# Reordering of the product schedules (FIRST1 and FIRST2) in the Winograd-style MLP

A Trainium2 kernel in Tile, reviewed for correctness before it was run.

## The reference

~~~python
import jax, jax.numpy as jnp
from jax import lax
import numpy as np
D_MODEL = 1024
BATCH = 1
SEQ = 128
DEPTH = 1
DEC_BATCH = 1
DEC_SEQ = 512
PAST_LEN = 128
GRID_W = 64
HEAD_DIM = 64
A_HEADS = 8
A_KV_HEADS = 2
B_HEADS = 8
A_WIDTH = A_HEADS * HEAD_DIM
A_KV_WIDTH = A_KV_HEADS * HEAD_DIM
B_WIDTH = B_HEADS * HEAD_DIM
D_FF = 4 * D_MODEL
WIN_H = 8
WIN_W = 16
Q_BLOCK = 128
ROPE_BASE = 10000.0
ROPE_PAIRS = HEAD_DIM // 4
RMS_EPS = 1e-6
N_MOD = 6
IN_SPLITS = (A_WIDTH, A_KV_WIDTH, A_KV_WIDTH, B_WIDTH, B_WIDTH, B_WIDTH, D_MODEL, D_MODEL)
IN_WIDTH = sum(IN_SPLITS)
SPLIT_POINTS = tuple(int(i) for i in np.cumsum(IN_SPLITS)[:-1])
NEG_INF = -1e30
kernel_name = 'hybrid_dit_gqa_natten_prefix_step'
def _rmsnorm(x, g):
    xf = x.astype(jnp.float32)
    inv = lax.rsqrt(jnp.mean(xf * xf, axis=-1, keepdims=True) + RMS_EPS)
    return (xf * inv).astype(x.dtype) * g
def _modulation(cvec, w_mod, b_mod):
    m = jax.nn.silu(cvec) @ w_mod + b_mod
    return jnp.split(m[:, None, :], N_MOD, axis=-1)
def _axial_rope_tables(t):
    pos = jnp.arange(t, dtype=jnp.int32)
    row = (pos // GRID_W).astype(jnp.float32)
    col = (pos % GRID_W).astype(jnp.float32)
    inv = ROPE_BASE ** (-jnp.arange(ROPE_PAIRS, dtype=jnp.float32) / ROPE_PAIRS)
    ang_r = row[:, None] * inv
    ang_c = col[:, None] * inv
    return jnp.cos(ang_r), jnp.sin(ang_r), jnp.cos(ang_c), jnp.sin(ang_c)
def _rot(x, cos, sin):
    cos = cos[None, :, None, :].astype(x.dtype)
    sin = sin[None, :, None, :].astype(x.dtype)
    x1, x2 = x[..., :ROPE_PAIRS], x[..., ROPE_PAIRS:]
    return jnp.concatenate([x1 * cos - x2 * sin, x1 * sin + x2 * cos], axis=-1)
def _axial_rope(x, tables):
    cr, sr, cc, sc = tables
    half = HEAD_DIM // 2
    return jnp.concatenate([_rot(x[..., :half], cr, sr), _rot(x[..., half:], cc, sc)], axis=-1)
def _block_attention(q, k, v):
    b, t, h, dh = q.shape
    kv = k.shape[2]
    rep = h // kv
    nb = t // Q_BLOCK
    qb = q.reshape(b, nb, Q_BLOCK, kv, rep, dh).transpose(1, 0, 2, 3, 4, 5)
    scale = dh ** -0.5
    def one(qblk):
        s = jnp.einsum('bqgrd,bkgd->bgrqk', qblk, k).astype(jnp.float32) * scale
        p = jax.nn.softmax(s, axis=-1).astype(v.dtype)
        return jnp.einsum('bgrqk,bkgd->bqgrd', p, v)
    o = lax.map(one, qb)
    return o.transpose(1, 0, 2, 3, 4, 5).reshape(b, t, h * dh)
def _neighbourhood_attention(q, k, v, ctx_k, ctx_v, rel_bias):
    b, t, h, dh = q.shape
    rows = t // GRID_W
    wh = min(WIN_H, rows)
    ww = WIN_W
    scale = dh ** -0.5
    qg = q.reshape(b, rows, GRID_W, h, dh)
    kg = k.reshape(b, rows, GRID_W, h, dh)
    vg = v.reshape(b, rows, GRID_W, h, dh)
    col = jnp.arange(GRID_W, dtype=jnp.int32)
    cstart = jnp.clip(col - ww // 2, 0, GRID_W - ww)
    col_mask = (col[None, :] >= cstart[:, None]) & (col[None, :] < cstart[:, None] + ww)
    dc_idx = jnp.clip(col[None, :] - col[:, None] + WIN_W - 1, 0, 2 * WIN_W - 2)
    n_loc = wh * GRID_W
    def row_block(r):
        rs = jnp.clip(r - wh // 2, 0, rows - wh)
        kr = lax.dynamic_slice_in_dim(kg, rs, wh, axis=1)
        vr = lax.dynamic_slice_in_dim(vg, rs, wh, axis=1)
        qr = lax.dynamic_index_in_dim(qg, r, axis=1, keepdims=False)
        s_loc = jnp.einsum('bqhd,bnkhd->bhqnk', qr, kr).astype(jnp.float32) * scale
        dr_idx = rs + jnp.arange(wh, dtype=jnp.int32) - r + WIN_H - 1
        bias = rel_bias[:, dr_idx[None, :, None], dc_idx[:, None, :]].astype(jnp.float32)
        s_loc = jnp.where(col_mask[:, None, :], s_loc + bias[None], NEG_INF).reshape(b, h, GRID_W, n_loc)
        s_ctx = jnp.einsum('bqhd,bkhd->bhqk', qr, ctx_k).astype(jnp.float32) * scale
        p = jax.nn.softmax(jnp.concatenate([s_loc, s_ctx], axis=-1), axis=-1).astype(v.dtype)
        o = jnp.einsum('bhqn,bnhd->bqhd', p[..., :n_loc], vr.reshape(b, n_loc, h, dh))
        return o + jnp.einsum('bhqk,bkhd->bqhd', p[..., n_loc:], ctx_v)
    o = lax.map(row_block, jnp.arange(rows, dtype=jnp.int32))
    return o.transpose(1, 0, 2, 3, 4).reshape(b, t, h * dh)
def _mixer_inputs(h, w_in, q_norm_g, k_norm_g):
    b, t, _ = h.shape
    aq, ak, av, bq, bk, bv, ga, gb = jnp.split(h @ w_in, SPLIT_POINTS, axis=-1)
    aq = _rmsnorm(aq.reshape(b, t, A_HEADS, HEAD_DIM), q_norm_g)
    ak = _rmsnorm(ak.reshape(b, t, A_KV_HEADS, HEAD_DIM), k_norm_g)
    av = av.reshape(b, t, A_KV_HEADS, HEAD_DIM)
    bq = bq.reshape(b, t, B_HEADS, HEAD_DIM)
    bk = bk.reshape(b, t, B_HEADS, HEAD_DIM)
    bv = bv.reshape(b, t, B_HEADS, HEAD_DIM)
    return aq, ak, av, bq, bk, bv, ga, gb
def _merge(a_o, b_o, ga, gb, w_br_a, w_br_b, w_out):
    m = jax.nn.sigmoid(ga) * (a_o @ w_br_a) + jax.nn.sigmoid(gb) * (b_o @ w_br_b)
    return m @ w_out
def _mlp(h, w_mlp_in, w_mlp_out):
    return jnp.square(jax.nn.relu(h @ w_mlp_in)) @ w_mlp_out
def _context_layer(x, c_ctx, lp):
    (w_mod, b_mod, n1, n2, w_in, qg, kg, nat_bias, w_br_a, w_br_b, w_out, w1, w2) = lp
    sh1, sc1, g1, sh2, sc2, g2 = _modulation(c_ctx[None, :], w_mod, b_mod)
    h = _rmsnorm(x, n1) * (1 + sc1) + sh1
    aq, ak, av, bq, bk, bv, ga, gb = _mixer_inputs(h, w_in, qg, kg)
    a_o = _block_attention(aq, ak, av)
    b_o = _block_attention(bq, bk, bv)
    x = x + g1 * _merge(a_o, b_o, ga, gb, w_br_a, w_br_b, w_out)
    h2 = _rmsnorm(x, n2) * (1 + sc2) + sh2
    x = x + g2 * _mlp(h2, w1, w2)
    return x, (ak, av, bk, bv)
def _latent_layer(x, c, ctx_ak, ctx_av, ctx_bk, ctx_bv, lp):
    (w_mod, b_mod, n1, n2, w_in, qg, kg, nat_bias, w_br_a, w_br_b, w_out, w1, w2) = lp
    t = x.shape[1]
    sh1, sc1, g1, sh2, sc2, g2 = _modulation(c, w_mod, b_mod)
    h = _rmsnorm(x, n1) * (1 + sc1) + sh1
    aq, ak, av, bq, bk, bv, ga, gb = _mixer_inputs(h, w_in, qg, kg)
    tables = _axial_rope_tables(t)
    aq = _axial_rope(aq, tables)
    ak = _axial_rope(ak, tables)
    a_o = _block_attention(aq, jnp.concatenate([ctx_ak, ak], axis=1), jnp.concatenate([ctx_av, av], axis=1))
    b_o = _neighbourhood_attention(bq, bk, bv, ctx_bk, ctx_bv, nat_bias)
    x = x + g1 * _merge(a_o, b_o, ga, gb, w_br_a, w_br_b, w_out)
    h2 = _rmsnorm(x, n2) * (1 + sc2) + sh2
    return x + g2 * _mlp(h2, w1, w2)
def setup_inputs(seed: int = 0) -> dict:
    key = jax.random.key(seed)
    ks = jax.random.split(key, 24)
    nrm = jax.random.normal
    f32 = jnp.float32
    d = D_MODEL
    return {
        'x_prompt': nrm(ks[0], (BATCH, SEQ, d), f32),
        'x_sample': nrm(ks[1], (DEC_BATCH, DEC_SEQ, d), f32),
        'cache_a_k': nrm(ks[2], (DEC_BATCH, DEPTH, PAST_LEN, A_KV_HEADS, HEAD_DIM), f32),
        'cache_a_v': nrm(ks[3], (DEC_BATCH, DEPTH, PAST_LEN, A_KV_HEADS, HEAD_DIM), f32),
        'cache_b_k': nrm(ks[4], (DEC_BATCH, DEPTH, PAST_LEN, B_HEADS, HEAD_DIM), f32),
        'cache_b_v': nrm(ks[5], (DEC_BATCH, DEPTH, PAST_LEN, B_HEADS, HEAD_DIM), f32),
        'c': nrm(ks[6], (DEC_BATCH, d), f32),
        'c_ctx': nrm(ks[7], (d,), f32),
        'w_mod': nrm(ks[8], (DEPTH, d, N_MOD * d), f32) * (0.5 * d ** -0.5),
        'b_mod': nrm(ks[9], (DEPTH, N_MOD * d), f32) * 0.01,
        'norm1_g': 1.0 + 0.01 * nrm(ks[10], (DEPTH, d), f32),
        'norm2_g': 1.0 + 0.01 * nrm(ks[11], (DEPTH, d), f32),
        'w_in': nrm(ks[12], (DEPTH, d, IN_WIDTH), f32) * d ** -0.5,
        'q_norm_g': 1.0 + 0.01 * nrm(ks[13], (DEPTH, HEAD_DIM), f32),
        'k_norm_g': 1.0 + 0.01 * nrm(ks[14], (DEPTH, HEAD_DIM), f32),
        'nat_bias': nrm(ks[15], (DEPTH, B_HEADS, 2 * WIN_H - 1, 2 * WIN_W - 1), f32) * 0.1,
        'w_br_a': nrm(ks[16], (DEPTH, A_WIDTH, d), f32) * A_WIDTH ** -0.5,
        'w_br_b': nrm(ks[17], (DEPTH, B_WIDTH, d), f32) * B_WIDTH ** -0.5,
        'w_out': nrm(ks[18], (DEPTH, d, d), f32) * d ** -0.5,
        'w_mlp_in': nrm(ks[19], (DEPTH, d, D_FF), f32) * d ** -0.5,
        'w_mlp_out': nrm(ks[20], (DEPTH, D_FF, d), f32) * D_FF ** -0.5,
        'final_norm_g': 1.0 + 0.01 * nrm(ks[21], (d,), f32),
    }
def reference(x_prompt, x_sample, cache_a_k, cache_a_v, cache_b_k, cache_b_v, c, c_ctx,
              w_mod, b_mod, norm1_g, norm2_g, w_in, q_norm_g, k_norm_g, nat_bias,
              w_br_a, w_br_b, w_out, w_mlp_in, w_mlp_out, final_norm_g):
    xp = x_prompt
    xs = x_sample
    ak_l, av_l, bk_l, bv_l = [], [], [], []
    for l in range(DEPTH):
        lp = (w_mod[l], b_mod[l], norm1_g[l], norm2_g[l], w_in[l], q_norm_g[l], k_norm_g[l],
              nat_bias[l], w_br_a[l], w_br_b[l], w_out[l], w_mlp_in[l], w_mlp_out[l])
        xp, (ak, av, bk, bv) = _context_layer(xp, c_ctx, lp)
        ak_l.append(ak)
        av_l.append(av)
        bk_l.append(bk)
        bv_l.append(bv)
        xs = _latent_layer(xs, c, cache_a_k[:, l], cache_a_v[:, l], cache_b_k[:, l], cache_b_v[:, l], lp)
    y_prompt = _rmsnorm(xp, final_norm_g)
    y_sample = _rmsnorm(xs, final_norm_g)
    new_a_k = jnp.stack(ak_l, axis=1)
    new_a_v = jnp.stack(av_l, axis=1)
    new_b_k = jnp.stack(bk_l, axis=1)
    new_b_v = jnp.stack(bv_l, axis=1)
    return (y_prompt, y_sample, new_a_k, new_a_v, new_b_k, new_b_v)
_drawn_inputs = setup_inputs
def setup_inputs(seed=0):
    import zlib
    import numpy as np
    out = dict(_drawn_inputs(seed))
    spreads = {}
    factors = {'cache_a_k': 8.0,
     'cache_a_v': 8.0,
     'cache_b_k': 5.364,
     'cache_b_v': 4.339,
     'b_mod': 3.775,
     'norm1_g': 6.096,
     'norm2_g': 8.0,
     'q_norm_g': 8.0,
     'k_norm_g': 5.818,
     'nat_bias': 8.0,
     'final_norm_g': 5.519}
    for name, (base, spread) in spreads.items():
        noise = np.random.default_rng([zlib.crc32(name.encode()), seed]).standard_normal(out[name].shape)
        drawn = base * np.exp(spread * noise) if base else spread * noise
        out[name] = __import__('jax').numpy.asarray(drawn.astype(out[name].dtype))
    for name, factor in factors.items():
        out[name] = (out[name] * factor).astype(out[name].dtype)
    return out
~~~

## The kernel before

This version passed the check below.

Parts that the change does not touch are left out, as marked.

~~~python
import math
from contextlib import ExitStack
import numpy as np
import concourse.bass as bass
import concourse.tile as tile
from concourse import mybir
from concourse._compat import with_exitstack
F32 = mybir.dt.float32
F32R = mybir.dt.float32r
AF = mybir.ActivationFunctionType
OP = mybir.AluOpType
AX = mybir.AxisListType
P = 128
NT = 640
HT = 320
KT = 8
EPS = 1e-6
FIRST = (4, 0, 5)
AFILL = (21, 29, 1, 10, 2, 6, 3, 14, 22)
BFILL = (30, 11, 7, 15, 12, 8, 16, 13, 9, 17)
GATES = (21, 29, 22, 30)
STEP = {"pa": 2100, "pp": 2500}
UNIT = 440
WPO = 4
WP1 = 0
KPOOL = 0
QPOOL = 1
QB = 1
QO = 0
QD = 0
QG = 1
QM = 1
LASTO = (0, 2, 1)
NG = 2
MCOST = 1500
LAG = (0, 4)
MAN = (0,)
NSMALL = 348
QP = 2
Q0P = 0
RL = 1
OU = 1800
MG = 2
W2P = 2
WARM = (15, 3, 2, 5, 0, 0, 3)
NMS = 9
W0P = 0
WAH = (4, 6)
NST = 3
NB = 4
NU = 6
NR = 5
BLKPOOL = (("A12", "A22"), ())
AUTO = (0, 0)
LAG3 = 5
POW = 0
SQP = 0
LOTAIL = tuple(("S4", n) for n in range(4))
NSUM = (1, 2)
TP = 4
TQ = 2
P3 = 8
GPV = 1
LOACC = (("in", 21, 22), ("in", 29, 30), ("in", 20, 23), ("in", 25, 26), ("in", 28, 34), ("br", 0, 8))
FINP = ()
HALVES = (slice(0, HT), slice(HT, NT))
@with_exitstack
def trunk_layer(ctx: ExitStack, tc: tile.TileContext, xT, small_in, wmodA, wmodB, tabs, cacheK, cacheV, bias,
                w_in, w_br, w_out, w1, w2, yT, akT, avT, bkT, bvT):
    nc = tc.nc
    PE, ACT, DVE = nc.tensor, nc.scalar, nc.vector
    MISC = nc.gpsimd
    DQ = (nc.gpsimd, nc.sync, nc.scalar)
    cst = ctx.enter_context(tc.tile_pool(name="cst", bufs=1))
    sp = ctx.enter_context(tc.tile_pool(name="sp", bufs=1))
    wp = ctx.enter_context(tc.tile_pool(name="wp", bufs=1))
    hp_ = ctx.enter_context(tc.tile_pool(name="hp", bufs=1))
    banks = ExitStack()
    ctx.callback(banks.close)
    BANKS = {"pp": {"g": 2, "s": 3, "t": 2, "o": 1}, "pa": {"S": 2, "t": 2, "o": 1, "g": 1}}
    psum = {}
    def open_banks(kind, name):
        banks.close()
        psum["p"] = banks.enter_context(tc.tile_pool(name=name, bufs=1, space=bass.MemoryType.PSUM, reuse_waits="tile"))
# ... lines 85 to 89 left out
    def open_phase(name, nu):
        phase.close()
        cur["p"] = phase.enter_context(tc.tile_pool(name=name, bufs=1, reuse_waits="tile"))
        cur["nu"] = nu
        return cur["p"]
    def u(name, dt=F32):
        return cur["p"].tile([P, NT], dt, tag="u", bufs=cur["nu"], name=name)
    def h_pair(name):
        return tuple(hp_.tile([P, NT], F32R, tag="h", bufs=16, name=name + x) for x in "hl")
    def o_tile(name, dt=F32):
        return hp_.tile([P, NT], dt, tag="o", bufs=9, name=name)
    def v_tile(name):
        return cur["v"].tile([P, NT], F32R, tag="v", bufs=16, name=name)
    def tt_tile(name):
        return cur["p"].tile([P, NT], F32R, tag="tt", bufs=12, name=name)
    def small(name, n=2, bufs=24):
        return sp.tile([P, n], F32, tag=f"s{n}", bufs=bufs, name=name)
    def ps_(tag, name):
        return psum["p"].tile([P, 512], F32, tag=tag, bufs=psum["n"][tag], name=name)
    def ps_g():
        return ps_("g", "pg")
    def ps_2():
        return psum["p"].tile([P, 2, 512], F32, tag="S", bufs=2, name="pss")
# ... lines 113 to 122 left out
    pk = cst.tile([P, NSMALL], F32, name="pk")
# ... lines 124 to 128 left out
    ones = cst.tile([P, P], F32, name="ones")
    DVE.memset(ones, 1.0 / 1024.0)
    eps = cst.tile([P, 1], F32, name="eps")
    DVE.memset(eps, EPS)
    qg = cst.tile([P, 1], F32, name="qg")
    DVE.tensor_scalar(qg, qk_g[:, 0:1], 0.125, None, op0=OP.mult)
    MS, W0S = {}, {}
    def mod_load(f, qs=range(2)):
        for q in qs:
            st = p0.tile([P, 1024], F32, tag="ms", bufs=NMS, name="ms")
            nc.sync.dma_start(st, wmodA[f, :, q * 1024:(q + 1) * 1024])
            MS[f, q] = st
    def w0_load(q):
        for n in FIRST:
            W0S[n, q] = p0.tile([P, 256], F32, tag="ws", bufs=6, name="ws")
            nc.sync.dma_start(W0S[n, q], w_in[n][:, q * 256:(q + 1) * 256])
    xs = []
    def x_load(i):
        x = p0.tile([P, 2, NT], F32, tag="x2", bufs=4, name=f"x{i}")
# ... lines 148 to 156 left out
    sc_e = cst.tile([P, KT, 2], F32, name="sc_e")
    dr = ctx.enter_context(tc.tile_pool(name="dr", bufs=1, space=bass.MemoryType.DRAM))
    silu = dr.tile([2, KT, P], F32, name="silu")
    b1 = cst.tile([P, 48], F32, name="b1")
# ... lines 161 to 194 left out
    class Weights:
# ... lines 196 to 201 left out
        def feed(self):
            while self.nd < len(self.order) and self.busy < NST:
                key, src = self.order[self.nd]
                self.st[key] = st = wp.tile([P, KT, P], F32, tag="st", bufs=NST, name="wst")
# ... lines 206 to 208 left out
        def conv(self):
# ... lines 210 to 213 left out
            if key in EXTRA:
                self.extra = True
                hi, lo = (dp.tile([P, KT, P], F32R, tag="w4" + x, bufs=1, name="w4") for x in "hl")
            else:
                hi, lo = (wp.tile([P, KT, P], F32R, tag="w" + x, bufs=3, name="w" + x) for x in "hl")
# ... lines 219 to 253 left out
    OPS = []
    WPOOLSET = {("out", n) for n in range(WPO, KT)} | {("w1", n) for n in range(WP1)}
    EXTRA = {("out", 4), ("w1", 0)}
    LOSET = {(x, n) for x, a, b in LOACC for n in range(a, b) if x != "in" or n not in GATES[2:]}
    W = Weights()
# ... lines 259 to 272 left out
    SEGS = {0: ((slice(0, P), 0), (slice(P, HT), 1)), 1: ((slice(HT, NT), 1),),
# ... lines 274 to 290 left out
    W0 = [tuple(p0.tile([P, KT, P], F32R, tag="w0", bufs=6, name="w0") for _ in "hl") for _ in FIRST]
# ... lines 292 to 302 left out
    def mod_rows(f, eng=ACT):
        rows[f] = p0.tile([P, 256], F32, tag="mrow", bufs=2, name="mrow")
# ... lines 305 to 359 left out
    def silu_rows():
        t, r = p0.tile([P, 16], F32, name="silu_c"), p0.tile([P, P], F32, name="silu_r")
# ... lines 362 to 443 left out
    spill = [dr.tile([P, NT], F32, name=f"gate{n}") for n in GATES]
    cos, sin = (kp.tile([P, 512], F32, name=x) for x in ("cos", "sin"))
    nc.sync.dma_start(cos, tabs[0])
    nc.sync.dma_start(sin, tabs[1])
    cv = kp.tile([P, NT], F32, name="cv")
    nc.sync.dma_start(cv, cacheV)
    SHUF = [(i + 16) % 32 for i in range(32)]
    def r_(name, dt=F32):
        return kp.tile([P, 512], dt, tag="r", bufs=NR, name=name)
    def rf(name):
        return kp.tile([P, 512], F32, tag="rf", bufs=2, name=name)
    def qs_tile():
        return kp.tile([P, NT], F32R, tag="qs", bufs=6, name="qs")
    def kt_tile(name):
        return kp.tile([P, 896], F32R, tag="k", bufs=8, name=name)
# ... lines 459 to 489 left out
    def kr_tile():
        return kp.tile([P, 896], F32, tag="kr", bufs=1, name="kr")
# ... lines 492 to 507 left out
    def v_stack(raw, cvp, bank=ps_x):
        v = kp.tile([P, 6 * 256], F32R, tag="V", bufs=2, name="vst")
# ... lines 510 to 533 left out
    SUMS, RC = {}, {}
# ... lines 535 to 595 left out
    BQ = ((P, 320, 1, 320), (192, 384, 0, 0), (448, 384, 0, P), (576, 320, 1, 0))
    BP = (320, 0, 0, 0)
    KROWS = (((0, 192, 0), (192, HT, 320)), ((HT, 576, 448), (576, NT, 832)))
    VROWS = (((0, P, 0), (P, HT, 192)), ((HT, 576, 384), (576, NT, P)))
    BG = (((5, 0, (64, 0, 256, 128)),), ((2, 0, (192, 128)), (3, 1, (256, 0))), ((4, 2, (128, 0)), (1, None, ())))
    EDGE = [tuple(kp.tile([P, 256], F32R, name=f"e{x}{i}") for x in "hl") for i in range(2)]
# ... lines 602 to 604 left out
    class HeadB:
# ... lines 606 to 610 left out
        def prefetch(self):
            self.bt = [kp.tile([P, NT], F32, tag="bt", bufs=4, name="bt") for _ in range(2)]
# ... lines 613 to 714 left out
    AQ, BQS, BK, BV = {}, {}, {}, {}
    after = []
    AO = [None] * 4
    BO = [None] * 4
# ... lines 719 to 829 left out
    F = Filler()
# ... lines 831 to 846 left out
    AK = k_stack(k_split(kraw, NT + P), 1, NT + P, (DQ[1],) * 2)
# ... lines 848 to 913 left out
    cur["v"] = v_pool.enter_context(tc.tile_pool(name="v", bufs=1, side="right", reuse_waits="tile"))
    mod_pool = ExitStack()
    ctx.callback(mod_pool.close)
    dp = mod_pool.enter_context(tc.tile_pool(name="mods", bufs=1, reuse_waits="tile"))
    parts = cst.tile([P, 2, 32, 2], F32, name="parts")
    mods = parts[:, 0]
    MODS = [*range(8), *(8 * i + f for f in range(KT) for i in (1, 2)), *range(24, 32)]
# ... lines 921 to 927 left out
            DVE.tensor_mul(m, m, wide(gn[:, 1, n0 - 16:n1 - 16]))
        else:
            DVE.tensor_add(m, m, wide(bm[:, 16 + n0:16 + n1]))
    def late_mods():
        cb = [tt_tile("cb") for _ in range(4)]
        for i in range(2):
            for q in range(2):
                MISC.dma_start(r32(cb[2 * q + i][:, :512]),
                               silu[i, 4 * q:4 * q + 4].rearrange("k p -> (k p)").partition_broadcast(P))
        for n in MODS:
            st = dp.tile([P, 1024], F32, tag="ms", bufs=3, name="wmt")
            DQ[QM].dma_start(st, wmodB[n])
            for q in range(2):
                for i in range(2):
                    t = dp.tile([P, 512], F32, tag="mt", bufs=2, name="mt")
                    DVE.scalar_tensor_tensor(t, st[:, q * 512:(q + 1) * 512], 1.0, r32(cb[2 * q + i][:, :512]), op0=OP.mult,
                                             op1=OP.mult, accum_out=parts[:, q, n, i:i + 1])
                if q == 0:
                    yield
            if n in (7, 31):
                mods_done(n - 7, n + 1)
            elif 16 <= n < 24 and n % MG == MG - 1:
                mods_done(n - 8 - MG + 1, n - 8 + 1)
                mods_done(n - MG + 1, n + 1)
            yield
    lm = late_mods()
    lm_n = [0, 0]
    def mod_step(n=1):
        for _ in range(min(n, 64 - lm_n[0])):
            next(lm)
            lm_n[0] += 1
    def mod_pace(used, pe=3220):
        lm_n[1] = min(lm_n[1] + pe - used, 4000)
        while lm_n[1] > 0 and lm_n[0] < 64:
            mod_step()
            lm_n[1] -= MCOST
    def mod(chunk, f):
        return mods[:, 8 * chunk + f]
    def sigmoid(ps, s=None):
        s = s or u("sg")
        ACT.activation(s[:, :HT], ps, AF.Exp, scale=-1.0)
        ACT.activation(s[:, :HT], s[:, :HT], AF.Ln, bias=1.0)
        ACT.activation(s[:, :HT], s[:, :HT], AF.Exp, scale=-1.0)
        return s
    class Units:
        n = 0
        def ps(self):
            self.n += 1
            return (ps_g, ps_s, ps_t, ps_s, ps_g, ps_s, ps_t)[self.n % 7]()[:, :HT]
    un = Units()
    manual = ExitStack()
    ctx.callback(manual.close)
    if MAN:
        manual.enter_context(tc.manual_schedule(engines={(DVE.engine, ACT.engine, PE.engine)[i] for i in MAN}))
    AOS, BOS = [], []
    for j in range(4):
        for src, dst in ((AO[j], AOS), (BO[j], BOS)):
            d = (tt_tile("osh"), o_tile("osl", F32R))
            split(d, src)
            dst.append(d)
    M = []
    for n in range(KT):
        wa, wb = (None if g in GATES else W.get("in", g) for g in (18 + n, 26 + n))
        wr = W.get("br", n)
        m = (v_tile("mh"), v_tile("ml"))
        sg = {}
        for i, w in enumerate((wa, wb)):
            for h in range(2):
                if w is None:
                    s = u("sg")
                    MISC.dma_start(s[:, :HT], spill[GATES.index(18 + 8 * i + n)][:, HALVES[h]])
                    sg[i, h] = sigmoid(s[:, :HT], s)
                    continue
                ps = un.ps()
                gemm(ps, w, H1, h)
                sg[i, h] = sigmoid(ps)
            if w is not None:
                W.done()
                for h in range(2):
                    mod_pace(650)
        for h in range(2):
            sl = HALVES[h]
            for i, src in enumerate((AOS, BOS)):
                ps = un.ps()
                gemm(ps, wr, src, h, range(4 * i, 4 * i + 4))
                DVE.tensor_mul(sg[i, h][:, :HT], ps, sg[i, h][:, :HT])
            DVE.tensor_add(sg[0, h][:, :HT], sg[0, h][:, :HT], sg[1, h][:, :HT])
            ACT.activation(m[0][:, sl], sg[0, h][:, :HT], AF.Copy)
            DVE.tensor_sub(m[1][:, sl], sg[0, h][:, :HT], r32(m[0][:, sl]))
            mod_pace(2600 if n < KT - 1 else 5000)
        W.done()
        M.append(m)
    mod_step(16 - lm_n[0])
    def order(n, tail):
        a = [(i, h) for i in range(n - tail) for h in range(2)]
        return a + [(i, h) for h in range(2) for i in range(n - tail, n)]
    side = []
    def unit(w, x, h):
        ps = un.ps()
        flush_later()
        for k in range(KT):
            gemm_k(ps, w, x, h, k, k, k == 0, k == KT - 1)
            if k == 3 and side:
                side.pop(0)()
        if side:
            side.pop(0)()
        return ps
    def units(todo, x, late):
        bank = [un.ps() for _ in todo]
        for ks in (range(late), range(late, KT)):
            for ps, (w, h) in zip(bank, todo):
                for k in ks:
                    gemm_k(ps, w, x, h, k, k, k == 0, k == KT - 1)
                if side:
                    side.pop(0)()
        return bank
    def add_gated(n, ps, h, chunk):
        off = HALVES[h].start
        for sl, g in SEGS[h]:
            DVE.scalar_tensor_tensor(X1[n][:, sl], ps[:, sl.start - off:sl.stop - off], mod(chunk, n)[:, g:g + 1],
                                     X1[n][:, sl], op0=OP.mult, op1=OP.add)
    def norm_pieces(acc, last, rstd, h, apply):
        return [lambda: None] * LAG[h] + [lambda: rstd_half(acc, last, rstd, HALVES[h])] + [lambda f=f: apply(range(f, min(f + NG, KT)))
                                                     for f in range(0, KT, NG)]
    def norm2(fs, h):
        mod_step(16 + 4 * (fs.stop + -fs.stop % MG) - lm_n[0])
        modulate([(H2[f], X1[f], mod(2, f), mod(1, f)) for f in fs], rstd2, h)
    X1 = {}
    acc2, rstd2 = u("acc2"), u("rstd2")
    H2 = [h_pair(f"hh{f}") for f in range(KT)]
    Wt = {}
    for n, h in order(KT, 4):
        if n not in Wt:
            Wt[n] = W.get("out", n)
            X1[n] = o_tile(f"x1_{n}")
            nc.sync.dma_start(X1[n], xT[:, n, :])
        ps = unit(Wt[n], M, h)
        if h:
            W.done("out", n)
        add_gated(n, ps, h, 0)
        sq = sq_add(acc2, X1[n], n, HALVES[h])
        if n < KT - 4 or h == 0 and n < KT - 1:
            mod_pace(OU)
        elif n == KT - 1:
            side += norm_pieces(acc2, sq, rstd2, h, lambda fs, h=h: norm2(fs, h))
    def final(fs, sl):
        for f in fs:
            DVE.tensor_mul(X1[f][:, sl], X1[f][:, sl], rstd3[:, sl])
            (nc.sync, nc.scalar)[f % 2].dma_start(yT[:, f, sl], X1[f][:, sl])
    def relu2(dst, src, h):
        r, sl = u("rl"), HALVES[h]
        ACT.activation(r[:, :HT], src, AF.Relu)
        if RL:
            ACT.activation(r[:, :HT], r[:, :HT], AF.Square)
            ACT.activation(dst[0][:, sl], r[:, :HT], AF.Copy)
        else:
            ACT.activation(dst[0][:, sl], r[:, :HT], AF.Square)
        def rest():
            if not RL:
                DVE.tensor_mul(r[:, :HT], r[:, :HT], r[:, :HT])
            DVE.tensor_sub(dst[1][:, sl], r[:, :HT], r32(dst[0][:, sl]))
        flush_later(posts)
        posts.append(rest)
    T = [{}, {}, {}]
    L0, L1 = slice(0, HT), slice(HT, NT)
    def t_pieces(k):
        raw = {}
        def cut(dst, src, sl0, sl1):
            ACT.activation(dst[0][:, sl0], src, AF.Copy)
            later.append(lambda: DVE.tensor_sub(dst[1][:, sl1], src, r32(dst[0][:, sl0])))
        def p0():
            if k == 2:
                mod_step(64 - lm_n[0])
            for i in range(3):
                T[i][k] = tt_tile(f"t{i + 1}_{k}")
            for i in range(2):
                raw[i] = u("hr")
                DVE.tensor_add(raw[i], r32(H2[k + 4 * i][0]), r32(H2[k + 4 * i][1]))
            raw[2] = u("t12")
            DVE.tensor_sub(raw[2][:, L0], raw[0][:, L1], raw[0][:, L0])
            cut((T[0][k], T[0][k]), raw[2][:, L0], L0, L1)
        def p1():
            DVE.tensor_sub(raw[2][:, L1], raw[1][:, L1], raw[2][:, L0])
            cut((T[1][k], T[1][k]), raw[2][:, L1], L0, L1)
        def p2():
            DVE.tensor_sub(raw[0][:, L0], raw[1][:, L1], raw[0][:, L1])
            cut((T[2][k], T[2][k]), raw[0][:, L0], L0, L1)
        def p2b():
            t4[k] = tp2.get()
            DVE.tensor_sub(t4[k], raw[1][:, L0], raw[2][:, L1])
        def p3():
            cut(H2[k], t4[k], L1, L1)
            for t in H2[k + 4]:
                ACT.activation(t[:, L1], r32(t[:, L1]), AF.Copy, scale=-1.0)
        return [p0, p1, p2, p2b, p3]
    def natural(k0, sl):
        return lambda k: (H2[k0 + k][0][:, sl], H2[k0 + k][1][:, sl])
    def formed(i):
        return lambda k: (T[i - 1][k][:, L0], T[i - 1][k][:, L1])
    FIRST1 = [("A11", 0), ("A22", 0), ("S3", 0), ("S3", 1), ("A22", 1), ("A12", 0), ("A11", 1), ("S2", 0), ("A12", 1),
              ("S1", 0), ("S2", 1), ("S3", 2), ("S4", 0), ("A22", 2), ("S1", 1), ("A11", 2), ("S4", 1), ("A12", 2),
              ("S2", 2), ("S3", 3), ("S1", 2), ("A22", 3), ("A11", 3), ("S4", 2), ("A12", 3), ("S2", 3)]
    FIRST0 = [("A11", 0), ("A11", 1), ("A11", 2), ("A12", 0), ("A12", 1), ("A11", 3), ("A12", 2), ("A12", 3)]
    FIRST2 = [("A11", 0), ("S1", 3, 1), ("A11", 1), ("S4", 3, 1), ("A12", 0), ("A12", 1),
              ("A11", 2), ("A11", 3), ("A12", 2), ("A12", 3)]
    def products():
        for c in range(4):
            for o, n in FIRST1 if c else ():
                yield 1, c, n, o
            for x in FIRST2 if c else FIRST0:
                yield (1 if len(x) > 2 else 2), c, x[1], x[0]
            for o in ("S3", "A22", "S2", "S1", "S4"):
                for n in range(4):
                    yield 2, c, n, o
    SEQ = list(products())
    class Operands:
        def __init__(self):
            self.st = {}
            self.loads = []
            for l, c, n, o in SEQ:
                k = (l, c, n, "A" if o in ("A11", "A12") else "B")
                if k not in self.loads:
                    self.loads.append(k)
            self.t = {}
            self.nl = self.nc = 0
            self.busy = {"A": 0, "B": 0}
        def src(self, l, c, n, e):
            return (w1[8 * c + 2 * n + e] if l == 1 else w2[c, 2 * n + e]).rearrange("p (k n) -> p k n", k=KT)
        def feed(self):
            while self.nl < len(self.loads):
                l, c, n, x = self.loads[self.nl]
                if x == "A":
                    if W.nd < len(W.order) or W.busy + self.busy["A"] >= NST:
                        return
                    t = wp.tile([P, KT, P], F32, tag="st", bufs=NST, name="wst")
                else:
                    if not bp or self.busy["B"] >= NB:
                        return
                    t = bp[0].tile([P, KT, P], F32, tag="sb", bufs=NB, name="wsb")
                nc.sync.dma_start(t, self.src(l, c, n, x == "B"))
                self.st[l, c, n, x] = t
                if x == "B":
                    nc.gpsimd.dma_start(t[:, 0:4], self.src(l, c, n, 0)[:, 0:4], accum_op=OP.add)
                self.busy[x] += 1
                self.nl += 1
        def free(self, *k):
            del self.st[k]
            self.busy[k[3]] -= 1
        def conv(self):
            self.feed()
            l, c, n, o = SEQ[self.nc]
            k = (l, c, n, "A" if o in ("A11", "A12") else "B")
            t = self.st[k]
            t = t[:, 0:4] if o in ("A11", "S3", "S2", "S4") else t[:, 4:8]
            w = wp.tile([P, KT, P], F32R, tag="w" + "hl"[self.nc % 2], bufs=3, name="wb")
            ACT.activation(w[:, 0:4], t, AF.Copy)
            if (l, c) == (2, 3) and (o, n) in LOTAIL:
                ACT.activation(w[:, 4:8], t, AF.Copy, scale=-1.0)
                nc.gpsimd.dma_start(w[:, 4:8], t.bitcast(F32R), accum_op=OP.add)
            else:
                (nc.gpsimd if o in BLKPOOL[l - 1] else DVE).tensor_sub(w[:, 4:8], t, r32(w[:, 0:4]))
            if o in ("S3", "S2", "A22"):
                e, half = {"S3": (1, 1), "S2": (0, 1), "A22": (1, 0)}[o]
                nc.gpsimd.dma_start(t, self.src(l, c, n, e)[:, 4 * half:4 * half + 4], accum_op=OP.add)
            elif o in ("A12", "S4"):
                self.free(*k)
            self.t[SEQ[self.nc]] = w
            W.live += 1
            self.nc += 1
            self.feed()
        def ahead(self):
            self.feed()
            while self.nc < len(SEQ) and W.live < 6 and (SEQ[self.nc][0], *SEQ[self.nc][1:3],
                                                         "A" if SEQ[self.nc][3] in ("A11", "A12") else "B") in self.st:
                self.conv()
        def get(self, x):
            while x not in self.t:
                self.conv()
            return self.t.pop(x)
    bp, pp8 = [], []
    def bank():
        return pp8[0].tile([P, 512], F32, tag="b", bufs=8, name="b")[:, :HT]
    class Temps:
        def __init__(self):
            self.spare = []
        def get(self):
            if not self.spare:
                t = u("tp")
                self.spare += [t[:, L0], t[:, L1]]
            return self.spare.pop(0)
    class Pair:
        pass
    tp1, tp2 = Temps(), Temps()
    pairs, HID, OPD = {}, {}, {}
    XOF = {"A11": "B11", "A12": "B21", "S3": "T3", "S2": "T2", "A22": "T4", "S1": "T1", "S4": "N22"}
    XN = {"A11": natural(0, L0), "A12": natural(4, L0), "S3": formed(3), "S2": formed(2), "A22": natural(0, L1),
          "S1": formed(1), "S4": natural(4, L1)}
    def opd(c, name):
        if (c, name) not in OPD:
            OPD[c, name] = (bp[0].tile([P, 8, HT], F32R, tag="op3", bufs=1, name="op") if len(OPD) % 3 == 2 else
                            m.tile([P, 8, HT], F32R, tag="op", bufs=2, name="op"))
        return OPD[c, name]
    def hid_raw(c, b):
        if (c, b) not in HID:
            HID[c, b] = m.tile([P, 4, HT], F32, tag=f"hid{b}", bufs=1, name=f"hid{b}")
        return HID[c, b]
    def operand(c, name, ks=slice(0, 4)):
        t, src = opd(c, name), hid_raw(c, {"B11": 11, "B21": 21, "T4": 21, "N22": 22}.get(name, 12))[:, ks]
        hi, lo = t[:, ks], t[:, 4 + ks.start:4 + ks.stop]
        if name == "N22":
            ACT.activation(hi, src, AF.Copy, scale=-1.0)
            DVE.scalar_tensor_tensor(lo, src, -1.0, r32(hi), op0=OP.mult, op1=OP.subtract)
        else:
            ACT.activation(hi, src, AF.Copy)
            DVE.tensor_sub(lo, src, r32(hi))
    def t_raw(c, name, ks=slice(0, 4)):
        b11, b12, b21, b22 = (hid_raw(c, b)[:, ks] for b in (11, 12, 21, 22))
        if name == "T3":
            DVE.tensor_sub(b12, b22, b12)
        elif name == "T2":
            DVE.tensor_add(b12, b12, b11)
        elif name == "T4":
            DVE.tensor_sub(b21, b21, b12)
        else:
            DVE.tensor_sub(b12, b22, b12)
    def relu2r(dst, src):
        ACT.activation(dst, src, AF.Relu)
        ACT.activation(dst, dst, AF.Square)
    def layer1(c, n, o, b, p):
        if o == "A11":
            p.pv, p.w, p.x = tp1.get(), tp1.get(), tp2.get()
            ACT.activation(p.pv, b, AF.Copy)
        if o == "A12":
            relu2r(hid_raw(c, 11)[:, n], b)
        if o in ("A11", "S3") and hasattr(p, "bA11") and hasattr(p, "bS3"):
            DVE.tensor_add(p.w, p.pv, p.bS3)
            if hasattr(p, "bA22"):
                DVE.tensor_sub(p.x, p.bA22, p.w)
        if o == "S2":
            DVE.tensor_add(p.x, p.x, b)
            relu2r(hid_raw(c, 21)[:, n], p.x)
        if o == "S1":
            DVE.tensor_sub(p.w, b, p.w)
            relu2r(hid_raw(c, 22)[:, n], p.w)
        if o == "S4":
            DVE.tensor_sub(p.pv, p.pv, b)
            relu2r(hid_raw(c, 12)[:, n], p.pv)
    def gate_half(i, src, h, g=None):
        g = (mods if g is None else g)[:, 24 + i]
        off = HALVES[h].start
        for sl, j in SEGS[h]:
            DVE.scalar_tensor_tensor(X1[i][:, sl], src[:, sl.start - off:sl.stop - off], g[:, j:j + 1],
                                     X1[i][:, sl], op0=OP.mult, op1=OP.add)
    nrm = {0: [], 1: []}
    direct = {0: [], 1: []}
    def done_half(i, h):
        x, first_, last_ = X1[i][:, HALVES[h]], not nrm[h], len(nrm[h]) == KT - 1
        if first_:
            nrm[h].append(tt_tile("acc3"))
        else:
            nrm[h].append(None)
        acc = r32(nrm[h][0][:, L0])
        q = acc if first_ else r32(tt_tile("sq3")[:, L0])
        ACT.activation(q, x, AF.Square)
        if len(nrm[h]) > KT - NSUM[h]:
            direct[h].append(q)
        elif not first_:
            (nc.gpsimd if SQP else DVE).tensor_add(acc, acc, q)
        ACT.activation(x, x, AF.Copy, scale=gn[:, 2, i:i + 1])
        if last_:
            rs = r32(tt_tile("rstd3")[:, L0])
            def norm():
                b = bank()
                for k, a in enumerate([acc] + direct[h]):
                    PE.matmul(b, ones, a, start=k == 0, stop=k == NSUM[h])
                if POW:
                    DVE.tensor_scalar(rs, b, EPS, -0.5, op0=OP.add, op1=OP.pow)
                else:
                    ACT.activation(rs, b, AF.Ln, bias=eps)
                    ACT.activation(rs, rs, AF.Exp, scale=-0.5)
            def final(f):
                y = X1[f][:, HALVES[h]]
                (DVE if h or f not in FINP else nc.gpsimd).tensor_mul(y, y, rs)
                (nc.sync, nc.scalar)[f % 2].dma_start(yT[:, f, HALVES[h]], y)
            side.extend([lambda: None] * (0 if h else LAG3) + [norm] + [lambda f=f: final(f) for f in range(KT)])
    WS = [None] * 4
    def fold(n):
        for h in range(2):
            gate_half(2 * n + 1, WS[n], h, neg)
    def layer2(c, n, o, b, p):
        if c < 3:
            if o == "A11":
                WS[n] = tp1.get()
                ACT.activation(WS[n], b, AF.Copy)
                gate_half(2 * n, WS[n] if GPV else b, 1)
            elif o == "S3":
                DVE.tensor_add(WS[n], WS[n], b)
            else:
                e, h = {"A12": (0, 0), "A22": (1, 0), "S2": (1, 0), "S1": (1, 1), "S4": (0, 1)}[o]
                gate_half(2 * n + e, b, h, neg if o == "S4" else None)
            return
        if o == "A11":
            p.pv = tp1.get()
            ACT.activation(p.pv, b, AF.Copy)
            gate_half(2 * n, b, 1)
        if o == "A12":
            gate_half(2 * n, b, 0)
            done_half(2 * n, 0)
        if o == "S3":
            DVE.tensor_add(p.pv, p.pv, b)
        if o == "A22":
            p.x = tp2.get()
            DVE.tensor_sub(p.x, b, p.pv)
            gate_half(2 * n + 1, p.pv, 1, neg)
        if o == "S2":
            DVE.tensor_add(p.x, p.x, b)
            gate_half(2 * n + 1, p.x, 0)
            done_half(2 * n + 1, 0)
        if o == "S1":
            gate_half(2 * n + 1, b, 1)
            done_half(2 * n + 1, 1)
        if o == "S4":
            gate_half(2 * n, b, 1, neg)
            done_half(2 * n, 1)
    OPS.append(Operands())
    v_pool.close()
    m = ctx.enter_context(tc.tile_pool(name="ops", bufs=1, side="right", reuse_waits="tile"))
    neg = parts[:, 1]
    def pairs_pool():
        mod_pool.close()
        bp.append(ctx.enter_context(tc.tile_pool(name="pairs", bufs=1, reuse_waits="tile")))
# ... lines 1359 to 1392 left out
    pp8.append(ctx.enter_context(tc.tile_pool(name="pp8", bufs=1, space=bass.MemoryType.PSUM, reuse_waits="tile")))
    side += [lambda: None] * P3 + [p for k in range(4) for p in t_pieces(k)[TP:] + [lambda: None]]
    OPS[0].ahead()
    for x in SEQ:
# ... lines 1397 to 1403 left out
        p = pairs.setdefault((l, c, n), Pair())
        whole = {"A12": "A11", "S1": "S2", "S4": "S2"}.get(o)
        b = getattr(p, "b" + whole) if whole else bank()
        setattr(p, "b" + o, b)
        for k in range(4):
            xh, xl = xk(k)
            PE.matmul(b, w[:, k], xh, start=not whole and k == 0, stop=False, skip_group_check=True)
            PE.matmul(b, w[:, k], xl, start=False, stop=False, skip_group_check=True)
            PE.matmul(b, w[:, 4 + k], xh, start=False, stop=o not in ("A11", "S2", "S1") and k == 3, skip_group_check=True)
        (layer1 if l == 1 else layer2)(c, n, o, b, p)
        W.live -= 1
        if l == 1 and o in ("A12", "S2") and n > 1:
            operand(c, "B11" if o == "A12" else "B21", slice(0, 3) if n == 2 else slice(3, 4))
        if l == 1 and o == "S2":
            fold(n)
        if l == 1 and o == "S4" and n > 1:
            t_raw(c, "T3", slice(0, 3) if n == 2 else slice(3, 4))
        if l == 2:
            if (o, n) == ("A11", 2):
                operand(c, "T3")
                t_raw(c, "T2")
                t_raw(c, "T4")
            if (o, n) == ("A11", 3):
                operand(c, "T4")
            if (o, n) == ("A12", 3):
                operand(c, "T2")
                t_raw(c, "T1")
            if (o, n) == ("S3", 3):
                operand(c, "T1")
            if (o, n) == ("S2", 3):
                operand(c, "N22")
        OPS[0].ahead()
# ... lines 1436 to 1440 left out
def _tiles(w, n0, n1):
    K = w.shape[0]
# ... lines 1443 to 1455 left out
def _bias_index():
    MASK, ZERO = 15 * 31, 15 * 31 + 1
# ... lines 1458 to 1468 left out
def _host(i):
# ... lines 1470 to 1481 left out
    qkg = np.stack([np.tile(a["q_norm_g"][0], 2), np.tile(a["k_norm_g"][0], 2)], axis=1)
# ... lines 1483 to 1493 left out
    nb = np.concatenate([nb, np.tile(np.array([[-1e30, 0.0]], f), (8, 1))], axis=1)
# ... lines 1495 to 1504 left out
_OUTS = dict(yT=(P, KT, NT), akT=(P, P), avT=(P, P), bkT=(4, P, P), bvT=(4, P, P))
def kernel(**inputs):
# ... lines 1507 to 1510 left out
    args = [nc.dram_tensor(k, v.shape, mybir.dt.from_np(v.dtype), kind="ExternalInput").ap() for k, v in arrays.items()]
    args += [nc.dram_tensor(k, s, F32, kind="ExternalOutput").ap() for k, s in _OUTS.items()]
# ... lines 1513 to 1525 left out
~~~

## The change

The MLP runs as seven block products per output group, and the schedule lists interleave groups so that the tensor engine always has work while DVE and ACT finish earlier epilogues. The new order issues `S2` of group 1 and `A11` of group 3 sooner. It delays the accumulating products `S1` and `S4` so that the bank they extend has been read by then. In the second-layer list, `A12` of group 0 moves ahead of the leftover first-layer `S4`. The arithmetic is meant to stay the same; only the issue order changes.

~~~diff
--- before.py
+++ after.py
@@ -1124,12 +1124,12 @@
         return lambda k: (H2[k0 + k][0][:, sl], H2[k0 + k][1][:, sl])
     def formed(i):
         return lambda k: (T[i - 1][k][:, L0], T[i - 1][k][:, L1])
     FIRST1 = [("A11", 0), ("A22", 0), ("S3", 0), ("S3", 1), ("A22", 1), ("A12", 0), ("A11", 1), ("S2", 0), ("A12", 1),
-              ("S1", 0), ("S2", 1), ("S3", 2), ("S4", 0), ("A22", 2), ("S1", 1), ("A11", 2), ("S4", 1), ("A12", 2),
-              ("S2", 2), ("S3", 3), ("S1", 2), ("A22", 3), ("A11", 3), ("S4", 2), ("A12", 3), ("S2", 3)]
+              ("S2", 1), ("S1", 0), ("S3", 2), ("A22", 2), ("S4", 0), ("S1", 1), ("A11", 2), ("S4", 1), ("A12", 2),
+              ("S2", 2), ("S3", 3), ("A11", 3), ("S1", 2), ("A22", 3), ("A12", 3), ("S2", 3), ("S4", 2)]
     FIRST0 = [("A11", 0), ("A11", 1), ("A11", 2), ("A12", 0), ("A12", 1), ("A11", 3), ("A12", 2), ("A12", 3)]
-    FIRST2 = [("A11", 0), ("S1", 3, 1), ("A11", 1), ("S4", 3, 1), ("A12", 0), ("A12", 1),
+    FIRST2 = [("A11", 0), ("S1", 3, 1), ("A11", 1), ("A12", 0), ("S4", 3, 1), ("A12", 1),
               ("A11", 2), ("A11", 3), ("A12", 2), ("A12", 3)]
     def products():
         for c in range(4):
             for o, n in FIRST1 if c else ():
~~~

## The check

The check is the build for the chip, then a run in the instruction-level simulator with its race detector on. The run must end, and the outputs must be finite and agree with the reference within bounds. The ways it can end:

A. it passes
B. a data race: two accesses to the same memory (SBUF, PSUM or DRAM) that nothing orders, a PSUM bank conflict among them
C. a semaphore race: a wait that different increments can meet, or an increment or clear that is not ordered with a wait and can change what the wait sees
D. deadlock or hang: instructions wait on each other for ever, whether the build finds the cycle, the simulator stops, or the run times out
E. NaN or inf turns up in an output or on the way
F. wrong values: finite, but they differ from the reference by more than the check allows
G. a read of memory that was never written or still holds another tile's data, or an access out of bounds
H. the build refuses the kernel: no space, an operand or instruction that the hardware rules do not allow, or a check of the builder such as low-precision accumulation
I. the chip stops the program with an error

## The review, before the run

Only the order of `SEQ` changes. The question is which order each consumer assumes.

**Weight operands: safe.** `conv` edits the B tile in place. `S3` must precede `S2`, `S2` must precede `S4`, and `A22` must precede `S1`. `S4` must come last because `elif o in ("A12", "S4"): self.free(*k)` drops the tile. The new per-group orders are:
- n=0: A11 A22 S3 A12 S2 S1 S4
- n=1 and n=2: S3 A22 A11 A12 S2 S1 S4
- n=3: S3 A11 A22 A12 S2 S1 S4

All of them satisfy these rules. Load order is unchanged: A0 B0 B1 A1 B2 A2 B3 A3. At most two A tiles are needed at once in the two changed lists (limit `NST` = 3). At most four B tiles are needed, in layer 2 (`NB` = 4). `conv` therefore meets no missing key.

**PSUM banks: safe.** `whole` puts A12 on A11's bank and S1 and S4 on S2's bank. S2, S1, S4 stay in that order in every group. Live banks in the new FIRST1 peak at 4 of 8, after `("A22", 2)`. Each fresh bank begins with `start=not whole and k == 0`. By the Trainium skill's page on PSUM this clears written-bits only in that bank, so another group's partial sum is untouched.

**Temporaries: no slot deadlock found.** `pv` and `w` share one `u` tile from A11(n) to S4(n). Two `x` halves share another. `WS` holds two more tiles until `fold`. The peak is five at A11(1), as before. The later S4(2) still overlaps only group 3.

**Hidden operands: safe.** `t_raw(c, "T3", slice(0, 3))` runs at S4(2), after S1 and S4 of groups 0 to 2. B11 and B21 are complete at A12(3) and S2(3), before layer 2 uses them. Moving A12(0) ahead of S4(3) only needs B21. The T3 operand is built at A11(2), after S4(3).

**Layer-1 epilogue: the place that deserves the least trust.** `p.x` gets its first value in exactly one statement:

`if o in ("A11", "S3") and hasattr(p, "bA11") and hasattr(p, "bS3"):`
followed by `if hasattr(p, "bA22"): DVE.tensor_sub(p.x, p.bA22, p.w)`.

This runs when the later of A11 and S3 is processed, and it writes `x` only if A22 has already been issued. There is no branch for `o == "A22"`. A22 must therefore precede the later of A11 and S3.

- n=0: A22 precedes S3. Good.
- n=1 and n=2: A22 precedes A11. Good.
- n=3, old list: `("S3", 3), ("S1", 2), ("A22", 3), ("A11", 3)`. Good.
- n=3, new list: `("S3", 3), ("A11", 3), ("S1", 2), ("A22", 3)`. At A11, `bS3` exists and `bA22` does not. `w` is formed and the subtraction is skipped. At A22 the bank is filled and nothing reads it.

Then `("S2", 3)` runs `DVE.tensor_add(p.x, p.x, b)`. It reads a half tile that nothing has written. This first happens in chunk c=1, since FIRST1 is skipped for c=0.

`tp2.get()` hands out halves of `u("tp")`, and a half is never returned to `spare`. Four calls in `t_pieces` use up two tiles. Groups 0 and 1 then share a tile, and groups 2 and 3 share the next. Group 3 holds the right half of a tile whose left half group 2 wrote at A11(2). The tile already has its slot, so the build has no obvious reason to object.

The bytes in that right half come from an earlier tenant of the `u` ring. The `hr`, `t12` and `tp` tiles were written at full width. The simulator refuses such a read. If the bytes happened never to have been written, they would be NaN. If the read were let through, `hid21[:, 3]` would be wrong, and with it `yT`. DVE order and the slot-reuse wait still order the accesses, so a race report is unlikely to come first.

Chances: A 2%, B 2%, C 1%, D 3%, E 7%, F 5%, G 77%, H 2%, I 1%.

Forecast: G.

## The result

The version read memory that it had not written, or went out of bounds.

~~~text
RuntimeError: Attempt to read data for sbuf tensor tp_7828 (id: 1169) accessed memory that's potentially conflicting with
  - tp_6994 (line 96, id: 1102)
~~~

## The repair

A later version passed the same check. Against the failing version:

~~~diff
--- before.py
+++ after.py
@@ -1120,19 +1120,19 @@
             for t in H2[k + 4]:
                 ACT.activation(t[:, L1], r32(t[:, L1]), AF.Copy, scale=-1.0)
         return [p0, p1, p2, p2b, p3]
     def natural(k0, sl):
         return lambda k: (H2[k0 + k][0][:, sl], H2[k0 + k][1][:, sl])
     def formed(i):
         return lambda k: (T[i - 1][k][:, L0], T[i - 1][k][:, L1])
     FIRST1 = [("A11", 0), ("A22", 0), ("S3", 0), ("S3", 1), ("A22", 1), ("A12", 0), ("A11", 1), ("S2", 0), ("A12", 1),
               ("S2", 1), ("S1", 0), ("S3", 2), ("A22", 2), ("S4", 0), ("S1", 1), ("A11", 2), ("S4", 1), ("A12", 2),
-              ("S2", 2), ("S3", 3), ("A11", 3), ("S1", 2), ("A22", 3), ("A12", 3), ("S2", 3), ("S4", 2)]
+              ("S2", 2), ("S3", 3), ("A22", 3), ("A11", 3), ("S1", 2), ("A12", 3), ("S2", 3), ("S4", 2)]
     FIRST0 = [("A11", 0), ("A11", 1), ("A11", 2), ("A12", 0), ("A12", 1), ("A11", 3), ("A12", 2), ("A12", 3)]
     FIRST2 = [("A11", 0), ("S1", 3, 1), ("A11", 1), ("A12", 0), ("S4", 3, 1), ("A12", 1),
               ("A11", 2), ("A11", 3), ("A12", 2), ("A12", 3)]
     def products():
         for c in range(4):
             for o, n in FIRST1 if c else ():
                 yield 1, c, n, o
             for x in FIRST2 if c else FIRST0:
                 yield (1 if len(x) > 2 else 2), c, x[1], x[0]
~~~

## Why

**The fault.** The new tail of `FIRST1` puts `("A11", 3)` before `("A22", 3)`. `layer1` has only one statement that gives `p.x` its first value:

`if o in ("A11", "S3") and hasattr(p, "bA11") and hasattr(p, "bS3"):`
`if hasattr(p, "bA22"): DVE.tensor_sub(p.x, p.bA22, p.w)` (two lines in the file)

It is reached when the later of A11 and S3 is handled. It writes `x` only if `bA22` has been set by then, and `bA22` is set when the A22 product is issued. No branch of `layer1` handles `o == "A22"`, so an A22 that arrives later writes its bank and nothing consumes it.

**Order of events for group 3, new list.**
1. `("S3", 3)`: `bA11` is missing, so the outer condition is false.
2. `("A11", 3)`: `p.x` is obtained with `tp2.get()` and `p.w` is formed. `bA22` is missing, so the subtraction is skipped.
3. `("S1", 2)` concerns another group.
4. `("A22", 3)`: no branch runs.
5. `("S2", 3)`: `DVE.tensor_add(p.x, p.x, b)` reads a half tile that no instruction has written.

`products` skips `FIRST1` for c=0, so c=1 is the first trip where this can happen.

**From there to the message.** `Temps.get` cuts a `u("tp")` tile into two halves. By the lines shown, `t_pieces` takes four halves from `tp2`. In c=1, groups 0 and 1 then share a tile, and so do groups 2 and 3. Group 2 wrote its left half, so the tile already held a slot. The right half still belonged to whatever tile had that slot earlier.

The tool says exactly this kind of thing: a read through `tp_7828` touches memory that conflicts with `tp_6994`, made at line 96. Counted from the marker "lines 85 to 89 left out", line 96 is the `return` of `u`. Reader and former owner are therefore both `tp` tiles of the `u` ring.

**The repair.** It changes one line of `FIRST1`: `("A22", 3)` moves to directly after `("S3", 3)`, ahead of `("A11", 3)` and `("S1", 2)`. At `("A11", 3)` all three banks now exist, so `x` becomes A22 minus `w` before `("S2", 3)` adds to it. This is a cure, because the missing term is computed again and the output check passes. Nothing was merely initialised to quiet the tool.

Passing `("S1", 2)` is incidental: that step works on group 2's weights, bank, temporaries and hidden slice, and A22 of group 3 touches none of these.

The other edits of the failing change stayed in the passing version. These are S2(1) ahead of S1(0), A22(2) ahead of S4(0), A11(3) ahead of S1(2), S4(2) moved to the end, and A12(0) ahead of S4(3) in `FIRST2`. None of them was the fault.

**Not settled.** The message names no instruction and no group. That the read is group 3's `S2` step follows from the code and from a repair that touches only that ordering. That it is the right half of a shared tile assumes that no left-out line takes or returns a `tp2` half.

An alternative would be to complete `x` when A22 comes last, by adding "A22" to the condition with care not to form `w` twice. Not run.

## On a chip

Yes, by the code. Nothing in the code would stop the read, so `x` for group 3 would be stale bytes plus the S2 bank, the A22 product would be lost, and `hid21[:, 3]` and then `yT` would be wrong. No chip run is shown.

## The review in hindsight

The forecast of G was right, and the tool's message agrees with it. The deciding step was to look for the only statement that gives `p.x` a first value, read off its condition (A22 before the later of A11 and S3), and test that against all four groups of the new list, with the old list beside it for group 3. Groups 0 to 2 passed and group 3 failed.

The review also said that the unwritten half would hold an earlier tenant's bytes from the `u` ring, and so be refused as a read of another tile's data. The message names an older `tp` tile, one of the three tenants it listed.

One statement was firmer than its support: which half group 3 holds was counted only from visible calls of `tp2.get()`, with parts of the loop left out. The fault does not depend on it, since `x` is unwritten in either half; the review used it to argue that the tile already had a slot and the build would not object. The areas it marked safe are not contradicted by the repaired version, which keeps every other reordering and passes.

## What to carry to other kernels

When a schedule list is reordered, derive from the epilogue code the set of orders it accepts, then test every group against it, not just the first. A guard such as `hasattr(p, "bA22")` that skips work silently is an ordering rule: look for a branch that does the work when that operand arrives last, and if there is none, the operand must come before the step that tests the guard. A skipped first write to a recycled tile can show up later, as a read of the former owner's bytes at the next in-place update.
